# A change to a kernel

A Trainium2 kernel in Tile. Each change is traced through the code before it is run; then its result is given, and at the end why.

## The inputs

From the reference program:

~~~python
D_MODEL = 1024
BATCH = 1
SEQ = 512
DEPTH = 1
N_META = 16
NORM_EPS = 1e-6
SSM_WIDTH = D_MODEL // 2
SSM_GROUP = 16
SSM_GROUPS = SSM_WIDTH // SSM_GROUP
SSM_STATE = 64
ML_WIDTH = D_MODEL
ML_HEADS = 4
ML_HEAD_DIM = ML_WIDTH // ML_HEADS
ML_CHUNK = 64
ML_CONV = 4
ML_QKV_BLOCK = 4
PEER_HEADS = 8
PEER_NKEYS = 128
PEER_EXPERTS = PEER_NKEYS * PEER_NKEYS
PEER_TOPK = 16
PEER_QDIM = 256
PEER_HALF = PEER_QDIM // 2
PEER_TOKEN_BLOCK = 256
IN_COLS = SSM_WIDTH + 2 * ML_WIDTH + 2 * D_MODEL
kernel_name = "hybrid_s5_mlstm_peer_block"
~~~

The reference program's inputs, by name, type and shape:

~~~text
x: float32 [1, 512, 1024]
meta_tokens: float32 [16, 1024]
norm1_g: float32 [1, 1024]
w_in: float32 [1, 1024, 4608]
ssm_a_re: float32 [1, 32, 64]
ssm_a_im: float32 [1, 32, 64]
ssm_log_dt: float32 [1, 32]
ssm_b_re: float32 [1, 32, 64, 16]
ssm_b_im: float32 [1, 32, 64, 16]
ssm_c_re: float32 [1, 32, 16, 64]
ssm_c_im: float32 [1, 32, 16, 64]
ssm_d: float32 [1, 512]
ssm_w_glu: float32 [1, 512, 512]
ssm_b_glu: float32 [1, 512]
w_ssm_out: float32 [1, 512, 1024]
ml_conv_w: float32 [1, 4, 1024]
ml_conv_b: float32 [1, 1024]
ml_wq: float32 [1, 256, 4, 4]
ml_wk: float32 [1, 256, 4, 4]
ml_wv: float32 [1, 256, 4, 4]
ml_w_if: float32 [1, 3072, 8]
ml_b_if: float32 [1, 8]
ml_norm_g: float32 [1, 1024]
ml_skip: float32 [1, 1024]
w_ml_out: float32 [1, 1024, 1024]
w_out: float32 [1, 1024, 1024]
norm2_g: float32 [1, 1024]
peer_w_q: float32 [1, 1024, 2048]
peer_sub_keys: float32 [1, 8, 2, 128, 128]
peer_u: float32 [1, 16384, 1024]
peer_v: float32 [1, 16384, 1024]
final_norm_g: float32 [1024]
~~~

## The kernel

This version passes the check below. Parts that the changes do not touch are left out, as marked.

~~~python
import math
from contextlib import ExitStack
import numpy as np
import concourse.bass as bass
import concourse.tile as tile
from concourse import mybir
from concourse.masks import make_identity
from concourse._compat import with_exitstack
F32 = mybir.dt.float32
F32R = mybir.dt.float32r
BF16 = mybir.dt.bfloat16
I32 = mybir.dt.int32
U32 = mybir.dt.uint32
AF = mybir.ActivationFunctionType
OP = mybir.AluOpType
AX = mybir.AxisListType
PSUM = bass.MemoryType.PSUM
DRAM = bass.MemoryType.DRAM
P = 128
D = 1024
NK = D // P
NM = 16
S = 512
T = NM + S
NT = S // P
EPS = 1e-6
G = 32
NP_ = G // 2
CH = 16
L = 8
NC_ = T // L
NCR = S // L
H = 4
DH = 256
PH = 8
NKEY = 128
TOPK = 16
NSEG = 2 * PH
NEG = -3.0e38
CNT = [TOPK // (a + 1) for a in range(TOPK)]
NCAND = sum(CNT)
PAR = (("a_re", 16), ("a_im", 16), ("log_dt", 16), ("b_re", 256), ("b_im", 256), ("c_re", 256), ("c_im", 256),
       ("b_glu", 4), ("conv_w", 32), ("conv_b", 8), ("w_if", 192), ("mnorm_g", 8), ("skip", 8),
       ("wqkv", 192))
TWO_PI = 2.0 * math.pi
MAGIC = 12582912.0
def f32(ap):
    return ap.bitcast(F32)
@with_exitstack
def tile_hybrid_block(ctx: ExitStack, tc: tile.TileContext, a: dict, out: bass.AP, dbg: dict | None = None):
    nc = tc.nc
    V, A, PE, GP, SY = nc.vector, nc.scalar, nc.tensor, nc.gpsimd, nc.sync
    def dump(name, ap):
        if dbg is not None and name in dbg:
            SY.dma_start(dbg[name], ap)
    cst = ctx.enter_context(tc.tile_pool(name="cst", bufs=1))
    dram = ctx.enter_context(tc.tile_pool(name="dram", bufs=1, space=DRAM))
    ident = cst.tile([P, P], F32, name="ident")
    make_identity(nc, ident)
    def split(hi, lo, src, eng=V):
        A.activation(hi, src, AF.Copy)
        eng.tensor_tensor(lo, src, f32(hi), op=OP.subtract)
    def mm3(ps, lh, ll, rh, rl, first, last):
        PE.matmul(ps, lh, rh, start=first, stop=False)
        PE.matmul(ps, lh, rl, start=False, stop=False)
        return PE.matmul(ps, ll, rh, start=False, stop=last)
    def rsqrt_cols(pool, ms, n, tag):
        e = pool.tile([P, n], F32, name=f"{tag}e", tag=f"{tag}e")
        V.tensor_scalar(e, ms, EPS, None, op0=OP.add)
        s = pool.tile([P, n], F32, name=f"{tag}s", tag=f"{tag}s")
        A.activation(s, e, AF.Sqrt)
        r = pool.tile([P, n], F32, name=f"{tag}r", tag=f"{tag}r")
        V.reciprocal(r, s)
        t = pool.tile([P, n], F32, name=f"{tag}t", tag=f"{tag}t")
        V.tensor_tensor(t, r, r, op=OP.mult)
        V.tensor_tensor(t, t, e, op=OP.mult)
        V.tensor_scalar(t, t, -0.5, 1.5, op0=OP.mult, op1=OP.add)
        o = pool.tile([P, n], F32, name=f"{tag}o", tag=f"{tag}o")
        V.tensor_tensor(o, r, t, op=OP.mult)
        return o
    h2d = dram.tile([S, D], F32, name="h2d")
    x0 = cst.tile([P, D], F32, name="x0")
    xnp = ctx.enter_context(tc.tile_pool(name="xnp", bufs=4))
    xh, xl = front(tc, a, dbg, cst, dram, xnp, ident, h2d, x0, dump, split, mm3, rsqrt_cols)
    peer(tc, a, out, dbg, cst, dram, xh, xl, ident, h2d, x0, dump, split, mm3, rsqrt_cols)
def front(tc, a, dbg, cst, dram, xnp, ident, h2d, x0, dump, split, mm3, rsqrt_cols):
    nc = tc.nc
    V, A, PE, GP, SY = nc.vector, nc.scalar, nc.tensor, nc.gpsimd, nc.sync
    es = ExitStack()
    with es:
        lng = es.enter_context(tc.tile_pool(name="lng", bufs=1))
        wp = es.enter_context(tc.tile_pool(name="wp", bufs=2))
        sm = es.enter_context(tc.tile_pool(name="sm", bufs=1))
        ps = es.enter_context(tc.tile_pool(name="ps", bufs=4, space=PSUM))
        pt = es.enter_context(tc.tile_pool(name="pt", bufs=4, space=PSUM))
        phase = {}
        nblk = [0]
        def half(name, slot, shape=(P, 4, T), dt=F32):
            pool = phase["pool"] if slot[0] == "p" else lng
            return pool.tile(list(shape), dt, tag=slot, name=name)
        def pmm(name, shape=(P, 512)):
            return ps.tile(list(shape), F32, tag="mm", name=name)
        def ptr(name, shape=(P, 512)):
            return pt.tile(list(shape), F32, tag="tr", name=name)
        def quart(name, shape=(P, 2, T), dt=F32):
            return phase["q"].tile(list(shape), dt, tag="q", name=name)
        def wblock(src, name, nk=NK):
            raw = wp.tile([P, NK, P], F32, tag="wraw", name=f"{name}_w", bufs=2)
            SY.dma_start(raw[:, :nk], src)
            hi = wp.tile([P, NK, P], F32R, tag="whi", name=f"{name}_h")
            lo = wp.tile([P, NK, P], F32R, tag="wlo", name=f"{name}_l")
            nblk[0] += 1
            split(hi[:, :nk], lo[:, :nk], raw[:, :nk], GP if nblk[0] % 2 and nblk[0] > 12 else V)
            return hi, lo
        def small(name, shape, src=None, eng=None, dt=F32):
            t = sm.tile(list(shape), dt, name=name)
            if src is not None:
                (eng or GP).dma_start(t, src)
            return t
        def tt(o, x, y, op, eng=V):
            eng.tensor_tensor(o, x, y, op=op)
        p5 = ExitStack()
        g1x = half("g1x", "mix0", (P, 2, D))
        g1 = g1x[:, 0]
        xg = []
        for i in range(0, NT, 2):
            t = half(f"x{i}", f"xct{i // 2}", (P, 2, D))
            for j in range(2):
                (SY, A)[j].dma_start(t[:, j], a["x"][(i + j) * P:(i + j + 1) * P, :])
                xg.append(t[:, j])
        xg.insert(0, g1x[:NM, 1])
        A.dma_start(xg[0], a["meta"])
        A.dma_start(g1, a["g1"].to_broadcast([P, D]))
        par = sm.tile([P, sum(n for _, n in PAR)], F32, name="par")
        SY.dma_start(par, a["par"])
        pv, o = {}, 0
        for nm, n in PAR:
            pv[nm] = par[:, o:o + n]
            o += n
        lam_r, lam_i, ldt, bglu, convb, mng, msk = (pv[n] for n in (
            "a_re", "a_im", "log_dt", "b_glu", "conv_b", "mnorm_g", "skip"))
        b_r, b_i, c_r, c_i = (pv[n].rearrange("p (q c) -> p q c", c=CH) for n in ("b_re", "b_im", "c_re", "c_im"))
        convw = pv["conv_w"].rearrange("p (k j) -> p k j", j=4)
        wqkv = pv["wqkv"].rearrange("p (n k d) -> p n k d", n=6, d=4)
        wif = pv["w_if"].rearrange("p (k g) -> p k g", g=8)
        bif = small("bif", (H, 2), a["b_if"], A)
        phase["pool"] = p5.enter_context(tc.tile_pool(name="p5", bufs=1))
        s5p = half("s5p", "pE", (P, 8, NP_, CH))
        nc_i, bb_r, bb_i, bt = (s5p[:, n] for n in range(4))
        bmask = small("bmask", (P, 32, 4))
        GP.memset(bmask, 1.0)
        GP.affine_select(bmask, bmask, pattern=[[-4, 32], [0, 4]], compare_op=OP.is_ge, fill=0.0, base=0,
                         channel_multiplier=1)
        GP.affine_select(bmask, bmask, pattern=[[4, 32], [0, 4]], compare_op=OP.is_ge, fill=0.0, base=3,
                         channel_multiplier=-1)
        def blockdiag(o, n, b0, nb, eng=GP):
            sh = [P, nb, 32, 4]
            tt(o.rearrange("p b (n d) -> p b n d", d=4), wqkv[:, n, b0:b0 + nb].unsqueeze(2).to_broadcast(sh),
               bmask.unsqueeze(1).to_broadcast(sh), OP.mult, eng)
        wg = small("wg", (P, 16, 36))
        V.memset(wg, 0.0)
        pg = ptr("wgp", (P, 16, 8))
        bdt = []
        for n in range(3):
            if n < 2:
                t2 = half(f"bdt{n}", f"xmt{n}", (P, 2, NK, P))
            t = t2[:, n // 2]
            blockdiag(t, 3 + n, 0, NK)
            bdt.append(t)
        def sp(name, shape=(P, NP_)):
            return sm.tile(list(shape), F32, name=name)
        dts = sp("dts")
        A.activation(dts, ldt, AF.Exp)
        ar, th = sp("ar"), sp("th")
        tt(ar, lam_r, dts, OP.mult)
        tt(th, lam_i, dts, OP.mult)
        mag = sp("mag")
        A.activation(mag, ar, AF.Exp)
        nn = sp("nn")
        V.tensor_scalar(nn, th, 1.0 / TWO_PI, MAGIC, op0=OP.mult, op1=OP.add)
        V.tensor_scalar(nn, nn, MAGIC, None, op0=OP.subtract)
        r = sp("red")
        c1, c2 = 6.28125, float(np.float32(0.0019350051879882812))
        c3 = TWO_PI - c1 - c2
        V.scalar_tensor_tensor(r, nn, -c1, th, op0=OP.mult, op1=OP.add)
        V.scalar_tensor_tensor(r, nn, -c2, r, op0=OP.mult, op1=OP.add)
        V.scalar_tensor_tensor(r, nn, -c3, r, op0=OP.mult, op1=OP.add)
        PI_ = float(np.nextafter(np.float32(math.pi), np.float32(0)))
        V.tensor_scalar(r, r, PI_, -PI_, op0=OP.min, op1=OP.max)
        sn, cs, rab = sp("sn"), sp("cs"), sp("rab")
        A.activation(sn, r, AF.Sin)
        A.activation(rab, r, AF.Abs)
        V.tensor_scalar(rab, rab, -1.0, math.pi / 2, op0=OP.mult, op1=OP.add)
        A.activation(cs, rab, AF.Sin)
        pw_r, pw_i = sp("pw_r", (P, NP_, L + 1)), sp("pw_i", (P, NP_, L + 1))
        V.memset(pw_r[:, :, 0], 1.0)
        V.memset(pw_i[:, :, 0], 0.0)
        tt(pw_r[:, :, 1], mag, cs, OP.mult)
        tt(pw_i[:, :, 1], mag, sn, OP.mult)
        tmp = sp("ptmp", (P, NP_, 4))
        def cmul(o_r, o_i, x_r, x_i, y_r, y_i, t, eng=V):
            tt(o_r, x_r, y_r, OP.mult, eng)
            tt(t, x_i, y_i, OP.mult, eng)
            tt(o_r, o_r, t, OP.subtract, eng)
            tt(o_i, x_r, y_i, OP.mult, eng)
            tt(t, x_i, y_r, OP.mult, eng)
            tt(o_i, o_i, t, OP.add, eng)
        for n in (1, 2, 4):
            sh = [P, NP_, n]
            cmul(pw_r[:, :, n + 1:2 * n + 1], pw_i[:, :, n + 1:2 * n + 1], pw_r[:, :, 1:n + 1], pw_i[:, :, 1:n + 1],
                 pw_r[:, :, n:n + 1].to_broadcast(sh), pw_i[:, :, n:n + 1].to_broadcast(sh), tmp[:, :, :n])
        l2, t1, fr, fi, am1 = sp("l2"), sp("t1"), sp("fr"), sp("fi"), sp("am1")
        tt(l2, lam_r, lam_r, OP.mult)
        tt(t1, lam_i, lam_i, OP.mult)
        tt(l2, l2, t1, OP.add)
        V.reciprocal(l2, l2)
        V.tensor_scalar(am1, pw_r[:, :, 1], -1.0, None, op0=OP.add)
        tt(fr, am1, lam_r, OP.mult)
        tt(t1, pw_i[:, :, 1], lam_i, OP.mult)
        tt(fr, fr, t1, OP.add)
        tt(fr, fr, l2, OP.mult)
        tt(fi, pw_i[:, :, 1], lam_r, OP.mult)
        tt(t1, am1, lam_i, OP.mult)
        tt(fi, fi, t1, OP.subtract)
        tt(fi, fi, l2, OP.mult)
        sh = [P, NP_, CH]
        cmul(bb_r, bb_i, b_r, b_i, fr.unsqueeze(2).to_broadcast(sh), fi.unsqueeze(2).to_broadcast(sh), bt)
        ss = small("ss", (P, NT + 1))
        V.memset(ss, float(D))
        sqt = half("sqt", "mix1", (P, 2, D))
        for i in range(NT + 1):
            n = P if i else NM
            sq = sqt[:, i % 2]
            A.activation(sq[:n], xg[i][:n], AF.Square, scale=1.0 / math.sqrt(D), accum_out=ss[:n, i:i + 1])
        rstd = rsqrt_cols(sm, ss, NT + 1, "n1")
        xnh = [xnp.tile([P, 4, T], F32R, tag="xn", name=f"xnh{j}") for j in range(2)]
        xnl = [xnp.tile([P, 4, T], F32R, tag="xn", name=f"xnl{j}") for j in range(2)]
        for i in range(NT + 1):
            n = P if i else NM
            c0 = NM + (i - 1) * P if i else 0
            V.scalar_tensor_tensor(xg[i][:n], xg[i][:n], rstd[:n, i:i + 1], g1[:n], op0=OP.mult, op1=OP.mult)
            for j in range(2):
                p = ptr(f"xt{i}{j}", (P, 4, P))
                for k in range(4):
                    PE.transpose(p[:, k, :n], xg[i][:n, (4 * j + k) * P:(4 * j + k + 1) * P], ident[:n, :n])
                split(xnh[j][:, :, c0:c0 + n], xnl[j][:, :, c0:c0 + n], p[:, :, :n])
        def proj(hi, lo, ps_, rhs, nk=NK):
            for k in range(nk):
                rh, rl = rhs(k)
                mm3(ps_, hi[:, k], lo[:, k], rh, rl, k == 0, k == nk - 1)
        ut = half("ut", "mix1", (P, 4, L, NC_))
        ud = dram.tile([G * CH, L, NC_], F32, name="ud")
        for b in range(4):
            hi, lo = wblock(a["w_in"][b], f"wu{b}")
            for n0, n1 in ((0, 34), (34, NC_)):
                p = pmm(f"u{b}{n0}", (P, L, n1 - n0))
                proj(hi, lo, p, lambda k: [x[k // 4][:, k % 4, n0 * L:n1 * L].rearrange("p (c t) -> p t c", t=L)
                                           for x in (xnh, xnl)])
                A.copy(ut[:, b, :, n0:n1], p)
            SY.dma_start(ud[b * P:(b + 1) * P], ut[:, b])
        for b in range(NK):
            PE.matmul(pg[:, b], bdt[0][:, b], wif[:, b], start=True, stop=False)
            PE.matmul(pg[:, b], bdt[1][:, b], wif[:, 8 + b], start=False, stop=True)
            PE.matmul(pg[:, 8 + b], bdt[2][:, b], wif[:, 16 + b], start=True, stop=True)
        V.tensor_copy(wg[:, :, 0:4], pg[:, :, 0:4])
        V.tensor_copy(wg[:, :, 32:36], pg[:, :, 4:8])
        V.tensor_scalar(nc_i, c_i, -1.0, None, op0=OP.mult)
        w1 = [half(f"w1{x}", f"pA{x}", (P, NP_, L, CH)) for x in "ri"]
        l3 = [half(f"l3{x}", f"pC{x}", (P, NP_, L, CH)) for x in "ri"]
        sh = [P, NP_, CH]
        for j in range(L):
            e = L - 1 - j
            cmul(w1[0][:, :, j], w1[1][:, :, j], bb_r, bb_i, pw_r[:, :, e].unsqueeze(2).to_broadcast(sh),
                 pw_i[:, :, e].unsqueeze(2).to_broadcast(sh), s5p[:, 4 + j % 2 + 2 * (j >= 5)], V if j < 5 else GP)
        for j in range(L):
            tb2 = s5p[:, 6 + j % 2]
            x_r, x_i = pw_r[:, :, j + 1].unsqueeze(2).to_broadcast(sh), pw_i[:, :, j + 1].unsqueeze(2).to_broadcast(sh)
            tt(l3[0][:, :, j], c_r, x_r, OP.mult, GP)
            tt(tb2, c_i, x_i, OP.mult, GP)
            tt(l3[0][:, :, j], l3[0][:, :, j], tb2, OP.subtract, GP)
            tt(l3[1][:, :, j], c_r, x_i, OP.mult, GP)
            tt(tb2, nc_i, x_r, OP.mult, GP)
            tt(l3[1][:, :, j], tb2, l3[1][:, :, j], OP.subtract, GP)
        xmt = [half(f"xmt{j}", f"xmt{j}") for j in range(2)]
        xct = [half(f"xct{j}", f"xct{j}") for j in range(2)]
        def xmconv(b):
            hi, lo = wblock(a["w_in"][4 + b], f"wx{b}")
            xm, xc = xmt[b // 4][:, b % 4], xct[b // 4][:, b % 4]
            for h in range(2):
                p = pmm(f"xm{b}{h}", (P, T // 2))
                proj(hi, lo, p, lambda k: [x[k // 4][:, k % 4, h * 264:(h + 1) * 264] for x in (xnh, xnl)])
                A.copy(xm[:, h * 264:(h + 1) * 264], p)
            V.tensor_scalar(xc, xm, convw[:, b, 3:4], convb[:, b:b + 1], op0=OP.mult, op1=OP.add)
            for s_ in (1, 2, 3):
                V.scalar_tensor_tensor(xc[:, s_:], xm[:, :T - s_], convw[:, b, 3 - s_:4 - s_], xc[:, s_:],
                                       op0=OP.mult, op1=OP.add)
            sg = half(f"silu{b}", "mix0", (P, T))
            A.activation(sg, xc, AF.Sigmoid)
            tt(xc, xc, sg, OP.mult)
        for b in range(4):
            xmconv(b)
        l1 = [half(f"l1{x}", f"pB{x}", (P, NP_, P)) for x in "ri"]
        for x in range(2):
            for q in range(4):
                p = ptr(f"l1p{x}{q}", (P, 4, P))
                for k in range(4):
                    PE.transpose(p[:, k], w1[x][:, 4 * q + k].rearrange("p l c -> p (l c)"), ident)
                A.copy(l1[x][:, 4 * q:4 * q + 4], p)
        gkd = half("gk", "pF", (P, 4, NP_, 2, CH))
        gk, gd_ = gkd[:, 0], gkd[:, 1]
        GP.memset(gkd[:, 2:], 0.0)
        for g in range(2):
            for x, c_ in enumerate((c_r, nc_i)):
                GP.tensor_copy(gkd[g * 64:(g + 1) * 64, 2 + x, :, g], c_[g * 64:(g + 1) * 64])
        A.dma_start(gd_.rearrange("p q g c -> p (q g c)"), a["ssm_d"].to_broadcast([P, G * CH]))
        for g in range(2):
            GP.affine_select(gd_[:, :, g], gd_[:, :, g], pattern=[[0, NP_], [-1, CH]], compare_op=OP.is_equal, fill=0.0,
                             base=-(L - 1) * CH, channel_multiplier=1)
        ug = half("ug", "mix1", (P, G, NC_))
        for t_ in range(L):
            (SY, A)[t_ % 2].dma_start(ug[t_ * CH:(t_ + 1) * CH], ud[:, t_, :].rearrange("(g c) n -> c g n", c=CH))
        vs = half("vs", "pE", (P, NC_, 2, NP_))
        for x in range(2):
            for q0, q1 in ((0, 7), (7, 14), (14, 16)):
                p = ptr(f"v{x}{q0}", (P, 7, NC_))
                for pr in range(q0, q1):
                    for g in range(2):
                        PE.matmul(p[g * 64:(g + 1) * 64, pr - q0], l1[x][:, pr, g * 64:(g + 1) * 64], ug[:, 2 * pr + g],
                                  start=True, stop=True)
                A.copy(vs[:, :, x, q0:q1].rearrange("p n q -> p q n"), p[:, :q1 - q0])
        gp_ = ptr("gk", (P, NP_, 2, CH))
        for b in range(4, NK):
            for pr in range(4 * (b - 4), 4 * (b - 3)):
                for x in range(2):
                    PE.matmul(gp_[:, pr], w1[x][:, pr].rearrange("p l c -> p (l c)"), gkd[:, 2 + x, pr],
                              start=x == 0, stop=x == 1)
            xmconv(b)
        tt(gk, gp_, gd_, OP.add)
        l2t = [half(f"l2t{j}", f"pD{j}", (P, G // 2, L, CH)) for j in range(2)]
        for j in range(2):
            V.memset(l2t[j], 0.0)
        for t_ in range(L):
            n = CH * (t_ + 1)
            for j in range(2):
                SY.dma_start(l2t[j][0:n, :, t_], gk[P - n:P, 8 * j:8 * j + 8].rearrange("p q g c -> p (q g) c"))
        st = half("st", "pBi", (P, NC_ - 1, 2, NP_))
        a8r = pw_r[:, :, L].unsqueeze(1).to_broadcast([P, 2, NP_])
        a8i = sp("a8i", (P, 2, NP_))
        V.tensor_scalar(a8i[:, 0], pw_i[:, :, L], -1.0, None, op0=OP.mult)
        V.tensor_copy(a8i[:, 1], pw_i[:, :, L])
        V.tensor_copy(st[:, 0], vs[:, 0])
        sc1, sc2 = sp("sc1", (P, 2, NP_)), sp("sc2", (P, 2, NP_))
        for n in range(1, NC_ - 1):
            tt(sc1, a8r, st[:, n - 1], OP.mult)
            tt(sc2[:, 0], a8i[:, 0], st[:, n - 1, 1], OP.mult)
            tt(sc2[:, 1], a8i[:, 1], st[:, n - 1, 0], OP.mult)
            tt(sc1, sc1, vs[:, n], OP.add)
            tt(st[:, n], sc1, sc2, OP.add)
        ys = half("ys", "pBr", (P, G, NCR))
        for q in range(2):
            for par in range(2):
                p = ptr(f"y{q}{par}", (P, 8, NCR))
                s_ = slice(par * 64, (par + 1) * 64)
                for i in range(8):
                    g = 16 * q + 2 * i + par
                    PE.matmul(p[:, i], l2t[g // 16][:, g % 16].rearrange("p l c -> p (l c)"), ug[:, g, 2:],
                              start=True, stop=False)
                    for x in range(2):
                        PE.matmul(p[:, i], l3[x][s_, g // 2].rearrange("p l c -> p (l c)"), st[s_, 1:, x, g // 2],
                                  start=False, stop=x == 1)
                A.copy(ys[:, 16 * q:16 * q + 16].rearrange("p (i r) n -> p r i n", r=2)[:, par], p)
        yd = dram.tile([L, G, CH, NCR], F32, name="yd")
        yt = half("yt", "pAr", (P, 4, L, NCR))
        for t_ in range(L):
            (SY, A)[t_ % 2].dma_start(yd[t_].rearrange("g c n -> c g n"), ys[t_ * CH:(t_ + 1) * CH])
        for t_ in range(L):
            (SY, A)[t_ % 2].dma_start(yt[:, :, t_], yd[t_].rearrange("(q g) c n -> (g c) q n", q=4))
        mix = [half(f"mix{j}", f"mix{j}", (P, 4, S)) for j in range(2)]
        for b in range(NK):
            hi, lo = wblock(a["w_in"][20 + b], f"wgs{b}")
            p = pmm(f"gs{b}")
            proj(hi, lo, p, lambda k: [x[k // 4][:, k % 4, NM:] for x in (xnh, xnl)])
            A.activation(mix[b // 4][:, b % 4], p, AF.Sigmoid)
        dump("ys_pre", yt)
        yg = half("yg", "pCr", (P, 4, S))
        A.activation(yg, yt.rearrange("p q l n -> p q (l n)"), AF.Gelu_apprx_tanh)
# ... lines 387 to 390 left out
        for b in range(4):
            hi, lo = wblock(a["w_glu"][b], f"wglu{b}", 4)
            p = pmm(f"glu{b}")
            proj(hi, lo, p, lambda k: [ygh[:, k], ygl[:, k]], 4)
            sg = half(f"sglu{b}", ("pBr", "pBi")[b % 2], (P, S))
            A.activation(sg, p, AF.Sigmoid, bias=bglu[:, b:b + 1])
            tt(yg[:, b], yg[:, b], sg, OP.mult)
            split(y2h[:, b], y2l[:, b], yg[:, b])
        dump("ys_glu", yg)
        for b in range(NK):
            hi, lo = wblock(a["w_ssm_out"][b], f"wso{b}", 4)
            p = pmm(f"so{b}", (P, L, NCR))
            proj(hi, lo, p, lambda k: [y2h[:, k], y2l[:, k]], 4)
            mv = mix[b // 4][:, b % 4].rearrange("p (n l) -> p l n", l=L)
            tt(mv, p, mv, OP.mult)
        p5.close()
        pm_ = ExitStack()
        phase["pool"] = pm_.enter_context(tc.tile_pool(name="pmh", bufs=2, reuse_waits="tile"))
        phase["q"] = pm_.enter_context(tc.tile_pool(name="pmq", bufs=13, reuse_waits="tile"))
        zs_ = {}
        def zgate(h):
            zs = quart(f"zs{h}", (P, NT, DH))
            for kk in range(2):
                hi, lo = wblock(a["w_in"][12 + 2 * h + kk], f"wz{h}{kk}")
                p = pmm(f"z{h}{kk}")
                proj(hi, lo, p, lambda k: [x[k // 4][:, k % 4, NM:] for x in (xnh, xnl)])
                zt = quart(f"zt{h}{kk}", (P, S))
                A.activation(zt, p, AF.Sigmoid)
                p = ptr(f"zp{h}{kk}", (P, NT, P))
                for i in range(NT):
                    PE.transpose(p[:, i], zt[:, i * P:(i + 1) * P], ident)
                A.copy(zs[:, :, kk * P:(kk + 1) * P], p)
            zs_[h] = zs
        qk_, v_ = {}, {}
        def queries(h):
# ... lines 426 to 429 left out
            for kk in range(2):
                b = 2 * h + kk
                src = xct[b // 4][:, b % 4]
                p = pmm(f"q{h}{kk}")
                PE.matmul(p, bd[:, 0, kk], src[:, NM:], start=True, stop=True)
                A.copy(qt[:, kk, NM:], p)
                p = pmm(f"k{h}{kk}")
                PE.matmul(p, bd[:, 1, kk], src[:, NM:], start=True, stop=True)
                V.tensor_copy(kt[:, kk, NM:], p)
                p = ptr(f"km{h}{kk}", (P, NM))
                PE.matmul(p, bd[:, 1, kk], src[:, :NM], start=True, stop=True)
                V.tensor_copy(kt[:, kk, :NM], p)
            qk_[h] = qt, kt
        def values(h):
# ... lines 444 to 446 left out
            vm = phase["q"].tile([NM, DH + 1], F32, tag="vm", name=f"vm{h}", bufs=H)
            V.memset(vt[:, :, DH:], 1.0)
            V.memset(vm[:, DH:], 1.0)
            for i in range(-1, NT):
                n = P if i >= 0 else NM
                c0 = NM + i * P if i >= 0 else 0
                p = ptr(f"v{h}{i}", (P, DH))
                for kk in range(2):
                    b = 2 * h + kk
                    PE.matmul(p[:n, kk * P:(kk + 1) * P], xmt[b // 4][:, b % 4, c0:c0 + n], bd[:, 0, kk],
                              start=True, stop=True)
                V.tensor_copy(vt[:, i, :DH] if i >= 0 else vm[:, :DH], p[:n])
            v_[h] = vt, vm
        rwa, rwb = half("rwa", "pm", (H, 4, T)), half("rwb", "pm", (H, 4, T))
        li, xf, e_, y_ = (rwa[:, n] for n in range(4))
        y2_, z_, lf = (rwb[:, n] for n in range(3))
        amu = phase["q"].tile([H, T], F32, tag="amu", name="amu", bufs=1)
        for h in range(2):
            c = slice(h * 264, (h + 1) * 264)
            p = ptr(f"gate{h}", (36, 264))
            for k in range(16):
                src = (xct if k < 8 else xmt)[(k % 8) // 4][:, k % 4, c]
                PE.matmul(p, wg[:, k], src, start=k == 0, stop=k == 15)
            A.activation(li[:, c], p[0:H], AF.Identity, bias=bif[:, 0:1])
# ... lines 471 to 474 left out
        queries(0)
        V.tensor_scalar(xf, xf, bif[:, 1:2], None, op0=OP.add)
        A.activation(e_, xf, AF.Abs)
        A.activation(e_, e_, AF.Exp, scale=-1.0)
        V.tensor_scalar(y_, e_, 2.0, None, op0=OP.add)
        V.reciprocal(y_, y_)
        tt(y_, y_, e_, OP.mult)
        tt(y2_, y_, y_, OP.mult)
        V.tensor_scalar(z_, y2_, 1.0 / 15, None, op0=OP.mult)
        for n in (13, 11, 9, 7, 5, 3):
            V.scalar_tensor_tensor(z_, z_, 1.0 / n, y2_, op0=OP.add, op1=OP.mult)
        V.scalar_tensor_tensor(z_, z_, 1.0, y_, op0=OP.add, op1=OP.mult)
        V.tensor_scalar(xf, xf, 0.0, None, op0=OP.min)
        V.scalar_tensor_tensor(lf, z_, -2.0, xf, op0=OP.mult, op1=OP.add)
        rst, fl, mr = e_, y_, y2_
        V.memset(rst, 1.0)
        ST = [0] + [NM + i * P for i in range(NT)] + [T]
        for s0 in ST[:-1]:
            V.memset(rst[:, s0:s0 + 1], 0.0)
        V.tensor_tensor_scan(fl, rst, lf, 0.0, op0=OP.mult, op1=OP.add)
        V.tensor_tensor_scan(mr, lf, li, 0.0, op0=OP.add, op1=OP.max)
# ... lines 496 to 501 left out
        A.activation(em, mr, AF.Exp, scale=-1.0)
# ... lines 503 to 506 left out
        def slot(j, i):
            return i * (i + 1) // 2 + j if j >= 0 else 10 + i
# ... lines 509 to 523 left out
        sel = phase["q"].tile([H, H, P], F32, tag="sel", name="sel", bufs=1)
        GP.memset(sel, 1.0)
        GP.affine_select(sel, sel, pattern=[[-1, H], [0, P]], compare_op=OP.is_equal, fill=0.0, base=0,
                         channel_multiplier=1)
        cmask = small("cmask", (P, P))
        GP.memset(cmask, 0.0)
        GP.affine_select(cmask, cmask, pattern=[[1, P]], compare_op=OP.is_ge, fill=-1.0e30, base=0,
                         channel_multiplier=-1)
        gm = [half(f"gm{j}", f"xmt{j}", (P, 4, S)) for j in range(2)]
        def gmgate(b):
            hi, lo = wblock(a["w_in"][28 + b], f"wgm{b}")
            p = pmm(f"gm{b}")
            proj(hi, lo, p, lambda k: [x[k // 4][:, k % 4, NM:] for x in (xnh, xnl)])
            A.activation(gm[b // 4][:, b % 4], p, AF.Sigmoid)
        OFF = [0, 512, 896, 1152]
        for h in range(H):
# ... lines 540 to 568 left out
            dn = sm.tile([P, NT], F32, tag="dn", name=f"dn{h}", bufs=2)
# ... lines 570 to 579 left out
            hss = sm.tile([P, NT], F32, tag="hss", name=f"hss{h}", bufs=2)
# ... lines 581 to 597 left out
        phase["pool"] = es.enter_context(tc.tile_pool(name="pe", bufs=1, reuse_waits="tile"))
# ... lines 599 to 615 left out
        def wout(c, slots):
            got = []
            for n in range(2):
                th = half(f"woh{c}{n}", slots[2 * n], (P, 4, 512), F32R)
                tl = half(f"wol{c}{n}", slots[2 * n + 1], (P, 4, 512), F32R)
                for m in range(2):
                    raw = wp.tile([P, 2, 512], F32, tag="wraw", name=f"wo{c}{n}{m}", bufs=2)
                    SY.dma_start(raw, a["w_out"][c, 2 * n + m])
                    split(th[:, 2 * m:2 * m + 2], tl[:, 2 * m:2 * m + 2], raw, V)
                got += [(th[:, k], tl[:, k]) for k in range(4)]
            return got
# ... lines 627 to 634 left out
        for c, slots in ((0, ("xct0", "xct1", "mix0", "xmt0")), (1, ("pA0", "pA1", "pB0", "pB1"))):
            wo = wout(c, slots)
            if c == 1:
                g2 = wp.tile([P, D], F32, tag="wraw", name="g2", bufs=2)
                A.dma_start(g2, a["g2"].to_broadcast([P, D]))
                xh = [xnp.tile([P, 4, S], F32R, tag="xn", name=f"x2h{j}") for j in range(2)]
                xl = [xnp.tile([P, 4, S], F32R, tag="xn", name=f"x2l{j}") for j in range(2)]
            for i in range(NT):
# ... lines 643 to 651 left out
                ss = sm.tile([P, 1], F32, tag="ss2", name=f"ss2{i}", bufs=2)
# ... lines 653 to 663 left out
def peer(tc, a, out, dbg, cst, dram, xh, xl, ident, h2d, x0, dump, split, mm3, rsqrt_cols):
    nc = tc.nc
    V, A, PE, GP, SY = nc.vector, nc.scalar, nc.tensor, nc.gpsimd, nc.sync
    NTD = NT - 1
    SD = NTD * P
    TB = 32
    JB = 4
    RA = 6
    NSP = 44
    SP_ = [j for j in range(NKEY) if j * NSP // NKEY != (j - 1) * NSP // NKEY]
    LATER = [j for j in range(NKEY) if j not in SP_]
    PACE = 3
    def tt(o, x, y, op, eng=V):
        eng.tensor_tensor(o, x, y, op=op)
    es = ExitStack()
    with es:
        pool = es.enter_context(tc.tile_pool(name="pp", bufs=1, reuse_waits="tile"))
        up = es.enter_context(tc.tile_pool(name="up", bufs=2, reuse_waits="tile"))
        hps = es.enter_context(tc.tile_pool(name="hps", bufs=2, space=PSUM))
        gd = dram.tile([SD // TB, P, NKEY, TB], F32, name="gd")
        ad = dram.tile([len(SP_), P, SD], F32, name="ad")
        acts = {}
        def load(j, eng):
            raw = up.tile([P, NK, P], F32, tag="uraw", name=f"u{j}", bufs=3)
            SY.dma_start(raw, a["ut"][j])
            hi = up.tile([P, NK, P], F32R, tag="uhi", name=f"uh{j}", bufs=3)
            lo = up.tile([P, NK, P], F32R, tag="ulo", name=f"ul{j}", bufs=3)
            split(hi, lo, raw, eng)
            return hi, lo
        def hidden(j, k0=0, k1=NK, eng=V):
            if k0 == 0:
                acts[j] = *load(j, eng), hps.tile([P, SD], F32, tag="h", name=f"h{j}")
            hi, lo, p = acts[j]
            for k in range(k0, k1):
                mm3(p, hi[:, k], lo[:, k], xh[k // 4][:, k % 4, P:], xl[k // 4][:, k % 4, P:], k == 0, k == NK - 1)
            if k1 == NK:
                acts[j] = up.tile([P, SD], F32, tag="act", name=f"act{j}", bufs=RA + 3)
                A.activation(acts[j], p, AF.Gelu_apprx_tanh)
                if j in SP_:
                    SY.dma_start(ad[SP_.index(j)], acts.pop(j))
        e0 = pool.tile([P, P], I32, name="e0")
        w0 = pool.tile([P, P], F32, name="w0")
        rp = ExitStack()
        rm = rp.enter_context(tc.tile_pool(name="rm", bufs=1, reuse_waits="tile"))
        mp = rp.enter_context(tc.tile_pool(name="mp", bufs=2, space=PSUM))
        rq = ExitStack()
        rw = rq.enter_context(tc.tile_pool(name="rq", bufs=2, reuse_waits="tile"))
        sv = [rm.tile([P, PH, 2, TOPK], F32, name=f"sv{i}") for i in range(NT)]
        si = [rm.tile([P, PH, 2, TOPK], U32, name=f"si{i}") for i in range(NT)]
        iot = rm.tile([P, P], F32, name="iot")
        GP.iota(iot, pattern=[[1, P]], base=0, channel_multiplier=0, allow_small_or_imprecise_dtypes=True)
        def top16(vals, idx, src, tmp):
            V.max(vals[:, 0:8], src)
            V.max_index(idx[:, 0:8], vals[:, 0:8], src)
            V.match_replace(tmp, in_to_replace=vals[:, 0:8], in_values=src, imm_value=NEG)
            V.max(vals[:, 8:16], tmp)
            V.max_index(idx[:, 8:16], vals[:, 8:16], tmp)
        for s_ in range(NSEG):
            raw = rw.tile([P, NK, P], F32, tag="qraw", name=f"wq{s_}")
            SY.dma_start(raw, a["w_q"][s_])
            hi = rw.tile([P, NK, P], F32R, tag="qhi", name=f"wqh{s_}")
            lo = rw.tile([P, NK, P], F32R, tag="qlo", name=f"wql{s_}")
            split(hi, lo, raw)
            p = mp.tile([P, S], F32, tag="mm", name=f"q{s_}")
            for k in range(NK):
                mm3(p, hi[:, k], lo[:, k], xh[k // 4][:, k % 4], xl[k // 4][:, k % 4], k == 0, k == NK - 1)
            qt = rw.tile([P, S], F32, tag="qt", name=f"qt{s_}")
            A.copy(qt, p)
            ky = rw.tile([P, P], F32, tag="ky", name=f"ky{s_}")
            GP.dma_start(ky, a["keys"][:, s_])
            sc = mp.tile([P, NT, P], F32, tag="sc", name=f"sc{s_}")
            for i in range(NT):
                PE.matmul(sc[:, i], qt[:, i * P:(i + 1) * P], ky, start=True, stop=True)
            for i in range(NT):
                tmp = rw.tile([P, P], F32, tag="tk", name=f"tk{s_}{i}")
                top16(sv[i][:, s_ // 2, s_ % 2], si[i][:, s_ // 2, s_ % 2], sc[:, i], tmp)
        rq.close()
        rw = rp.enter_context(tc.tile_pool(name="rw", bufs=2, reuse_waits="tile"))
        prs = {}
        def pairs_of(i, eng=GP):
            sf = rw.tile([P, PH, 2, TOPK], F32, tag="sf", name=f"sf{i}")
            V.tensor_copy(sf, si[i])
            V.tensor_scalar(sf[:, :, 0], sf[:, :, 0], float(NKEY), None, op0=OP.mult)
            cand = rw.tile([P, PH, NCAND], F32, tag="cand", name=f"cand{i}")
            cide = rw.tile([P, PH, NCAND], F32, tag="cide", name=f"cide{i}")
# ... lines 749 to 762 left out
            cs = rw.tile([P, PH, TOPK], F32, tag="cs", name=f"cs{i}")
            ci = rw.tile([P, PH, TOPK], U32, tag="ci", name=f"ci{i}")
            for h in range(PH):
                tmp = rw.tile([P, P], F32, tag="tk", name=f"tkc{i}{h}")
                top16(cs[:, h], ci[:, h], cand[:, h], tmp[:, :NCAND])
                yield
            cf = rw.tile([P, PH, TOPK], F32, tag="cf", name=f"cf{i}")
            V.tensor_copy(cf, ci)
            ef = rw.tile([P, PH, TOPK], F32, tag="ef", name=f"ef{i}")
            eqs = []
            for h in range(PH + 2):
                if h >= 2:
                    V.tensor_reduce(ef[:, h - 2], eqs[h - 2], axis=AX.X, op=OP.add)
                if h < PH:
                    sh = [P, TOPK, NCAND]
                    eq = rw.tile([P, TOPK, NCAND], F32, tag="eq", name=f"eq{i}{h}", bufs=3)
# ... lines 779 to 783 left out
            w = w0.rearrange("p (h k) -> p h k", h=PH) if i == 0 else rw.tile([P, PH, TOPK], F32, tag="gw", name=f"gw{i}")
# ... lines 785 to 787 left out
            sm_ = rw.tile([P, PH], F32, tag="sm_", name=f"sm_{i}")
# ... lines 789 to 792 left out
        def gates(i, beside):
            ef, w = prs[i]
            p = mp.tile([P, 2, P], F32, tag="tr", name=f"et{i}")
            PE.transpose(p[:, 0], ef.rearrange("p h k -> p (h k)"), ident)
            PE.transpose(p[:, 1], w.rearrange("p h k -> p (h k)"), ident)
            ei = rw.tile([P, 2, P], I32, tag="ei", name=f"ei{i}")
            V.tensor_copy(ei[:, 0], p[:, 0])
            wt = rw.tile([P, 3, P], F32, tag="wt", name=f"wt{i}")
# ... lines 801 to 804 left out
            for b in range(P // TB):
                stg = rw.tile([P, NKEY, TB], F32, tag="stg", name=f"stg{i}{b}")
                for q in range(TB // 4):
                    c = slice(b * TB + q * 4, b * TB + q * 4 + 4)
                    sh = [P, 4, P]
                    o1 = rw.tile(sh, F32, tag="o1", name=f"o1{i}{b}{q}", bufs=4)
                    o2 = rw.tile(sh, F32, tag="o2", name=f"o2{i}{b}{q}", bufs=4)
# ... lines 812 to 819 left out
                    p = mp.tile([P, 4, P], F32, tag=("mm", "sc", "tr")[q % 3], name=f"gp{i}{b}{q}")
# ... lines 821 to 826 left out
        def ready(j):
            if j in SP_:
                acts[j] = up.tile([P, SD], F32, tag="act", name=f"acl{j}", bufs=RA + 3)
                SY.dma_start(acts[j], ad[SP_.index(j)])
            else:
                hidden(j)
# ... lines 833 to 835 left out
        def fill(n):
            done[0] += n
            while todo and (len(SP_) * 4 - len(todo)) * whole < done[0] * len(SP_) * 4:
                j, h = todo.pop(0)
                hidden(j, 2 * h, 2 * h + 2, GP)
# ... lines 841 to 851 left out
        vp = es.enter_context(tc.tile_pool(name="vp", bufs=2, reuse_waits="tile"))
        acc = es.enter_context(tc.tile_pool(name="acc", bufs=1, space=PSUM))
        op_ = [acc.tile([P, D], F32, name=f"o{i}") for i in range(NTD)]
        hsl = pool.tile([P, P], F32, name="hsl")
        ac0 = pool.tile([P, D], F32, name="ac0")
        pace = []
        def after(ins, j):
            if j >= 0:
                tc.add_manual_dep(ins.ins, pace[j].ins.name, mybir.DependencyInfo(
                    mybir.DependencyClass.Sync, mybir.DependencyReason.SCHED_ONLY), reason="pace of the gathers")
        def gather(s_):
            g = vp.tile([P, D], F32, tag="gt", name=f"g{s_}", bufs=6)
# ... lines 864 to 866 left out
            if s_ < P:
                jk = vp.tile([P, D], BF16, tag="jk", name=f"jk{s_}", bufs=1)
# ... lines 869 to 877 left out
        for j in range(NKEY):
            if j + RA < NKEY:
                ready(j + RA)
            if j % JB == 0:
                gin = vp.tile([P, SD // TB, JB, TB], F32, tag="gin", name=f"gi{j}")
                SY.dma_start(gin, gd[:, :, j:j + JB].rearrange("b i j t -> i b j t"))
            w = vp.tile([P, SD], F32, tag="w", name=f"w{j}", bufs=3)
            raw = vp.tile([P, D], F32, tag="vraw", name=f"v{j}", bufs=4)
            SY.dma_start(raw, a["v"].rearrange("(i j) d -> i j d", j=NKEY)[:, j])
            vh = vp.tile([P, D], F32R, tag="vhi", name=f"vh{j}", bufs=3)
            vl = vp.tile([P, D], F32R, tag="vlo", name=f"vl{j}", bufs=3)
            split(vh, vl, raw)
            tt(w.rearrange("p (b t) -> p b t", t=TB), gin[:, :, j % JB], acts.pop(j).rearrange("p (b t) -> p b t", t=TB), OP.mult)
            wh = vp.tile([P, SD], F32R, tag="wh", name=f"wh{j}", bufs=3)
            wl = vp.tile([P, SD], F32R, tag="wl", name=f"wl{j}", bufs=3)
# ... lines 893 to 901 left out
        gf = pool.tile([P, D], F32, name="gf")
        SY.dma_start(gf, a["gf"].to_broadcast([P, D]))
        fin = es.enter_context(tc.tile_pool(name="fin", bufs=1, reuse_waits="tile"))
        hr = [fin.tile([P, D], F32, name=f"hr{i}") for i in range(NT)]
        for i in range(NT):
            SY.dma_start(hr[i], h2d[i * P:(i + 1) * P])
        for i in range(NT):
            y = hr[i]
            tt(y, ac0 if i == 0 else op_[i - 1], y, OP.add)
            sq = vp.tile([P, D], F32, tag="vraw", name=f"sq3{i}", bufs=4)
            ss = fin.tile([P, 1], F32, tag="ss3", name=f"ss3{i}", bufs=2)
# ... lines 913 to 919 left out
    def blocks(w):
        k, n = w.shape
        return c(w.reshape(k // P, P, n // P, P).transpose(2, 1, 0, 3))
    def cols(v):
        return c(v.reshape(-1, P).T)
    def pairs(v):
        return c(v.reshape(NP_, 2, 64, -1).transpose(1, 2, 0, 3).reshape(P, NP_, -1))
# ... lines 927 to 957 left out
def kernel(**inputs):
    import concourse.bacc as bacc
    from concourse.bass_utils import run_bass_kernel_spmd
    nc = bacc.Bacc("TRN2", target_bir_lowering=False, num_devices=1)
    arrays = {f"in_{k}": v for k, v in prepare(inputs).items()}
    aps = {k[3:]: nc.dram_tensor(k, v.shape, mybir.dt.from_np(v.dtype), kind="ExternalInput").ap()
           for k, v in arrays.items()}
    out = nc.dram_tensor("out", (S, D), F32, kind="ExternalOutput").ap()
    with tile.TileContext(nc) as tc:
        tile_hybrid_block(tc, aps, out)
    r = run_bass_kernel_spmd(nc, [arrays], core_ids=[0])
    return r.results[0]["out"].reshape(1, S, D)
~~~

## The check

Each version is built for the chip and then run in the instruction-level simulator with its race detector on. The run must end, and the outputs must be finite and agree with the reference within bounds. A version can fail by a data race, a semaphore race, a deadlock, NaN or inf, wrong values, a read of memory that it has not written, or a refusal by the build. The simulator fills memory that was never written with NaN and refuses most reads of bytes that still belong to an earlier tile. Tile gives a tile its slot at its first write; tiles of one tag take their slots in the order in which the code first writes them, while other ready work may be reordered; a deadlock over slots is found when the kernel is built. The race detector takes semaphore waits and drains, with what follows from them, as order. Queue order serves between TensorE's matmuls and transposes, except in the row-tile case below; on another engine it does not order a compute instruction's write after an earlier compute instruction's read, whatever the distance. It also counts as data races, when nothing orders them, two engines on one PSUM bank and 32-partition quadrant, reads included; two matmuls from different row tiles of one tiling mode into one bank and quadrant; and two Pool instructions in which different Q7 cores both read or both write the same 16 partitions, the cores being counted from each operand's start partition. A wait on an engine's compute instruction covers its earlier compute instructions. Most reads of SBUF or PSUM bytes last written under another tensor's name are refused, padding included.

## Change 1, to the kernel above

~~~diff
--- before.py
+++ after.py
@@ -167,6 +167,10 @@
             t = t2[:, n // 2]
             blockdiag(t, 3 + n, 0, NK)
             bdt.append(t)
+        for b in range(NK):
+            PE.matmul(pg[:, b], bdt[0][:, b], wif[:, b], start=True, stop=False)
+            PE.matmul(pg[:, b], bdt[1][:, b], wif[:, 8 + b], start=False, stop=True)
+            PE.matmul(pg[:, 8 + b], bdt[2][:, b], wif[:, 16 + b], start=True, stop=True)
         def sp(name, shape=(P, NP_)):
             return sm.tile(list(shape), F32, name=name)
         dts = sp("dts")
@@ -258,14 +262,32 @@
                                            for x in (xnh, xnl)])
                 A.copy(ut[:, b, :, n0:n1], p)
             SY.dma_start(ud[b * P:(b + 1) * P], ut[:, b])
-        for b in range(NK):
-            PE.matmul(pg[:, b], bdt[0][:, b], wif[:, b], start=True, stop=False)
-            PE.matmul(pg[:, b], bdt[1][:, b], wif[:, 8 + b], start=False, stop=True)
-            PE.matmul(pg[:, 8 + b], bdt[2][:, b], wif[:, 16 + b], start=True, stop=True)
         V.tensor_copy(wg[:, :, 0:4], pg[:, :, 0:4])
         V.tensor_copy(wg[:, :, 32:36], pg[:, :, 4:8])
         V.tensor_scalar(nc_i, c_i, -1.0, None, op0=OP.mult)
-        w1 = [half(f"w1{x}", f"pA{x}", (P, NP_, L, CH)) for x in "ri"]
+        phr, phi = (half(f"ph{x}", f"pA{x}", (P, 2, NP_, NC_)) for x in "ri")
+        phs = (phr[:, 0], phi[:, 0])
+        rho, sct = phr[:, 1], phi[:, 1]
+        V.memset(phs[0][:, :, 0], 1.0)
+        V.memset(phs[1][:, :, 0], 0.0)
+        for p in phs:
+            V.memset(p[:, :, NC_ - 1], 0.0)
+        un = sp("un", (P, 4, NP_))
+        t2 = sp("t2")
+        x_r, x_i = cs, sn
+        for n in range(3):
+            o_r, o_i = (phs[0][:, :, 1], phs[1][:, :, 1]) if n == 2 else (un[:, 2 * n], un[:, 2 * n + 1])
+            cmul(o_r, o_i, x_r, x_i, x_r, x_i, t2)
+            x_r, x_i = o_r, o_i
+        for n in (1, 2, 4, 8, 16, 32):
+            sh = [P, NP_, n]
+            cmul(*(p[:, :, n + 1:2 * n + 1] for p in phs), *(p[:, :, 1:n + 1] for p in phs),
+                 *(p[:, :, n:n + 1].to_broadcast(sh) for p in phs), sct[:, :, :n])
+        m8 = sp("m8")
+        A.activation(m8, ar, AF.Exp, scale=float(L))
+        V.tensor_copy(rho, m8.unsqueeze(2).to_broadcast([P, NP_, NC_]))
+        V.memset(rho[:, :, 0], 0.0)
+        w1 = [half(f"w1{x}", s_, (P, NP_, L, CH)) for x, s_ in (("r", "xct1"), ("i", "xmt1"))]
         l3 = [half(f"l3{x}", f"pC{x}", (P, NP_, L, CH)) for x in "ri"]
         sh = [P, NP_, CH]
         for j in range(L):
@@ -281,9 +303,11 @@
             tt(l3[1][:, :, j], c_r, x_i, OP.mult, GP)
             tt(tb2, nc_i, x_r, OP.mult, GP)
             tt(l3[1][:, :, j], tb2, l3[1][:, :, j], OP.subtract, GP)
-        xmt = [half(f"xmt{j}", f"xmt{j}") for j in range(2)]
-        xct = [half(f"xct{j}", f"xct{j}") for j in range(2)]
+        xmt, xct = [], []
         def xmconv(b):
+            if b % 4 == 0:
+                xmt.append(half(f"xmt{b // 4}", f"xmt{b // 4}"))
+                xct.append(half(f"xct{b // 4}", f"xct{b // 4}"))
             hi, lo = wblock(a["w_in"][4 + b], f"wx{b}")
             xm, xc = xmt[b // 4][:, b % 4], xct[b // 4][:, b % 4]
             for h in range(2):
@@ -297,10 +321,8 @@
             sg = half(f"silu{b}", "mix0", (P, T))
             A.activation(sg, xc, AF.Sigmoid)
             tt(xc, xc, sg, OP.mult)
-        for b in range(4):
-            xmconv(b)
         l1 = [half(f"l1{x}", f"pB{x}", (P, NP_, P)) for x in "ri"]
-        for x in range(2):
+        def l1part(x):
             for q in range(4):
                 p = ptr(f"l1p{x}{q}", (P, 4, P))
                 for k in range(4):
@@ -316,10 +338,27 @@
         for g in range(2):
             GP.affine_select(gd_[:, :, g], gd_[:, :, g], pattern=[[0, NP_], [-1, CH]], compare_op=OP.is_equal, fill=0.0,
                              base=-(L - 1) * CH, channel_multiplier=1)
+        gp_ = ptr("gk", (P, NP_, 2, CH))
+        def gkpart(b):
+            for pr in range(8 * b, 8 * b + 8):
+                for x in range(2):
+                    PE.matmul(gp_[:, pr], w1[x][:, pr].rearrange("p l c -> p (l c)"), gkd[:, 2 + x, pr],
+                              start=x == 0, stop=x == 1)
+        for b in range(4):
+            xmconv(b)
+            (l1part, gkpart)[b // 2](b % 2)
+        tt(gk, gp_, gd_, OP.add)
         ug = half("ug", "mix1", (P, G, NC_))
         for t_ in range(L):
             (SY, A)[t_ % 2].dma_start(ug[t_ * CH:(t_ + 1) * CH], ud[:, t_, :].rearrange("(g c) n -> c g n", c=CH))
-        vs = half("vs", "pE", (P, NC_, 2, NP_))
+        l2t = [half(f"l2t{j}", f"pD{j}", (P, G // 2, L, CH)) for j in range(2)]
+        for j in range(2):
+            V.memset(l2t[j], 0.0)
+        for t_ in range(L):
+            n = CH * (t_ + 1)
+            for j in range(2):
+                SY.dma_start(l2t[j][0:n, :, t_], gk[P - n:P, 8 * j:8 * j + 8].rearrange("p q g c -> p (q g) c"))
+        vs = half("vs", "pE", (P, 2, NP_, NC_))
         for x in range(2):
             for q0, q1 in ((0, 7), (7, 14), (14, 16)):
                 p = ptr(f"v{x}{q0}", (P, 7, NC_))
@@ -327,60 +366,54 @@
                     for g in range(2):
                         PE.matmul(p[g * 64:(g + 1) * 64, pr - q0], l1[x][:, pr, g * 64:(g + 1) * 64], ug[:, 2 * pr + g],
                                   start=True, stop=True)
-                A.copy(vs[:, :, x, q0:q1].rearrange("p n q -> p q n"), p[:, :q1 - q0])
-        gp_ = ptr("gk", (P, NP_, 2, CH))
+                A.copy(vs[:, x, q0:q1], p[:, :q1 - q0])
+        rt = half("rt", "pF", (P, 2, NP_, NC_))
+        sct2 = half("sct2", "pBr", (P, NP_, NC_))
+        def turn(o, v, sg):
+            for x, e_, t in ((0, V, sct), (1, GP, sct2)):
+                tt(o[:, x], v[:, x], phs[0], OP.mult, e_)
+                tt(t, v[:, 1 - x], phs[1], OP.mult, e_)
+                tt(o[:, x], o[:, x], t, OP.add if (x == 0) == (sg < 0) else OP.subtract, e_)
+        turn(rt, vs, -1)
+        for x in range(2):
+            V.tensor_tensor_scan(vs[:, x].rearrange("p q n -> p (q n)"), rho.rearrange("p q n -> p (q n)"),
+                                 rt[:, x].rearrange("p q n -> p (q n)"), 0.0, op0=OP.mult, op1=OP.add)
+        st = half("st", "pBi", (P, 2, NP_, NC_))
+        turn(st, vs, 1)
         for b in range(4, NK):
-            for pr in range(4 * (b - 4), 4 * (b - 3)):
-                for x in range(2):
-                    PE.matmul(gp_[:, pr], w1[x][:, pr].rearrange("p l c -> p (l c)"), gkd[:, 2 + x, pr],
-                              start=x == 0, stop=x == 1)
             xmconv(b)
-        tt(gk, gp_, gd_, OP.add)
-        l2t = [half(f"l2t{j}", f"pD{j}", (P, G // 2, L, CH)) for j in range(2)]
-        for j in range(2):
-            V.memset(l2t[j], 0.0)
-        for t_ in range(L):
-            n = CH * (t_ + 1)
-            for j in range(2):
-                SY.dma_start(l2t[j][0:n, :, t_], gk[P - n:P, 8 * j:8 * j + 8].rearrange("p q g c -> p (q g) c"))
-        st = half("st", "pBi", (P, NC_ - 1, 2, NP_))
-        a8r = pw_r[:, :, L].unsqueeze(1).to_broadcast([P, 2, NP_])
-        a8i = sp("a8i", (P, 2, NP_))
-        V.tensor_scalar(a8i[:, 0], pw_i[:, :, L], -1.0, None, op0=OP.mult)
-        V.tensor_copy(a8i[:, 1], pw_i[:, :, L])
-        V.tensor_copy(st[:, 0], vs[:, 0])
-        sc1, sc2 = sp("sc1", (P, 2, NP_)), sp("sc2", (P, 2, NP_))
-        for n in range(1, NC_ - 1):
-            tt(sc1, a8r, st[:, n - 1], OP.mult)
-            tt(sc2[:, 0], a8i[:, 0], st[:, n - 1, 1], OP.mult)
-            tt(sc2[:, 1], a8i[:, 1], st[:, n - 1, 0], OP.mult)
-            tt(sc1, sc1, vs[:, n], OP.add)
-            tt(st[:, n], sc1, sc2, OP.add)
         ys = half("ys", "pBr", (P, G, NCR))
+        mix = [half("mix0", "mix0", (P, 4, S))]
+        def gsgate(b, beside=None):
+            hi, lo = wblock(a["w_in"][20 + b], f"wgs{b}")
+            p = pmm(f"gs{b}")
+            for k in range(NK):
+                mm3(p, hi[:, k], lo[:, k], xnh[k // 4][:, k % 4, NM:], xnl[k // 4][:, k % 4, NM:], k == 0, k == NK - 1)
+                if beside:
+                    beside(k)
+            A.activation(mix[b // 4][:, b % 4], p, AF.Sigmoid)
         for q in range(2):
             for par in range(2):
-                p = ptr(f"y{q}{par}", (P, 8, NCR))
+                yp = ptr(f"y{q}{par}", (P, 8, NCR))
                 s_ = slice(par * 64, (par + 1) * 64)
-                for i in range(8):
+                def ypart(i):
                     g = 16 * q + 2 * i + par
-                    PE.matmul(p[:, i], l2t[g // 16][:, g % 16].rearrange("p l c -> p (l c)"), ug[:, g, 2:],
+                    PE.matmul(yp[:, i], l2t[g // 16][:, g % 16].rearrange("p l c -> p (l c)"), ug[:, g, 2:],
                               start=True, stop=False)
                     for x in range(2):
-                        PE.matmul(p[:, i], l3[x][s_, g // 2].rearrange("p l c -> p (l c)"), st[s_, 1:, x, g // 2],
+                        PE.matmul(yp[:, i], l3[x][s_, g // 2].rearrange("p l c -> p (l c)"), st[s_, x, g // 2, 1:NC_ - 1],
                                   start=False, stop=x == 1)
-                A.copy(ys[:, 16 * q:16 * q + 16].rearrange("p (i r) n -> p r i n", r=2)[:, par], p)
+                gsgate(2 * q + par, ypart)
+                A.copy(ys[:, 16 * q:16 * q + 16].rearrange("p (i r) n -> p r i n", r=2)[:, par], yp)
         yd = dram.tile([L, G, CH, NCR], F32, name="yd")
         yt = half("yt", "pAr", (P, 4, L, NCR))
         for t_ in range(L):
             (SY, A)[t_ % 2].dma_start(yd[t_].rearrange("g c n -> c g n"), ys[t_ * CH:(t_ + 1) * CH])
         for t_ in range(L):
             (SY, A)[t_ % 2].dma_start(yt[:, :, t_], yd[t_].rearrange("(q g) c n -> (g c) q n", q=4))
-        mix = [half(f"mix{j}", f"mix{j}", (P, 4, S)) for j in range(2)]
-        for b in range(NK):
-            hi, lo = wblock(a["w_in"][20 + b], f"wgs{b}")
-            p = pmm(f"gs{b}")
-            proj(hi, lo, p, lambda k: [x[k // 4][:, k % 4, NM:] for x in (xnh, xnl)])
-            A.activation(mix[b // 4][:, b % 4], p, AF.Sigmoid)
+        mix.append(half("mix1", "mix1", (P, 4, S)))
+        for b in range(4, NK):
+            gsgate(b)
         dump("ys_pre", yt)
         yg = half("yg", "pCr", (P, 4, S))
         A.activation(yg, yt.rearrange("p q l n -> p q (l n)"), AF.Gelu_apprx_tanh)
~~~

### Trace

1. The hunks, in order.
 - (a) The 24 `pg` matmuls move up to just after `blockdiag`. They use PSUM tag `tr`, `bdt` and `wif`.
 - (b) New `phr`/`phi` go on `pAr`/`pAi`, with views `phs`, `rho` and `sct`. New small tiles are `un`, `t2` and `m8`. `w1` moves to tags `xct1`/`xmt1`.
 - (c) `xmt`/`xct` become lists filled at b = 0 and b = 4.
 - (d) `l1part`, `gkpart` and `gp_` interleave with `xmconv(0..3)`. `gk` and `l2t` move ahead of `vs`.
 - (e) `vs` becomes `(P, 2, NP_, NC_)`. `rt` goes on `pF`, `sct2` on `pBr` and `st` on `pBi`. The 64-step recurrence becomes turn, scan, turn.
 - (f) `gsgate` interleaves with `ypart`, and `mix1` is allocated later.

2. Hunk (a): are all inputs of the moved matmuls written? `bdt[0]` is bdt0[:, 0], `bdt[1]` is bdt1[:, 0] and `bdt[2]` is bdt1[:, 1], all written by `blockdiag` above. `wif` is part of `par`, loaded by `SY.dma_start(par, a["par"])`. For b = 0, `pg[:, 0]` starts, accumulates and stops before `pg[:, 8]` starts. The Trainium skill's PSUM page says a start clears bits, not data, over the bank and the written quadrants, and the closed group adds nothing further. b = 3 and b = 7 repeat this.

3. Does the early `pg` starve tag `tr`? It holds one of four banks until the two `V.tensor_copy(wg...)` reads, while ten `xt` tiles pass through. Those copies need only the `pg` matmuls and the `wg` memset, neither of which needs an `xt` tile. Even an `xt` tile that takes pg's bank waits on work that does not wait on it. No cycle.

4. Hunk (b), phase table. The indices run 0 to 65. The memsets give column 0 (1 and 0) and column 65 (0). The squaring loop starts from `cs, sn`: n = 0 writes `un[:, 0]`, `un[:, 1]` (angle 2θ), n = 1 writes `un[:, 2]`, `un[:, 3]` (4θ), and n = 2 writes column 1 (8θ). Doubling then writes 2; 3–4; 5–8; 9–16; 17–32; 33–64. Columns 0 to 65 are all written, and each step reads only columns already present. The starred generators expand to o_r, o_i, x_r, x_i, y_r, y_i, and `sct[:, :, :n]` is written before it is read. No output overlaps an input.

5. `rho` is exp(8·ar) in every column, then 0 in column 0. `ar` is not rewritten after its product. `m8.unsqueeze(2).to_broadcast(...)` matches [P, 16, 66].

6. Sizes and tags. `phr` is 2·16·66·4 = 8448 bytes against w1's 8192. `rt` adds 256 bytes to `pF`, and `st` has 2112 floats against l1i's 2048 and the old 2080. `w1` needs 8192 bytes in a slot that already holds 4·528·4 = 8448. The small tiles gain `un`, `t2`, `m8` and lose `a8i`, `sc1`, `sc2`. Growth is small and the total cannot be formed.

7. Does `w1` in `xct1`/`xmt1` deadlock with its neighbours? Order on xct1: x2, w1r, xct1; x2 is last read by the transposes before `ut`. Order on xmt1: bdt1, w1i, xmt1; bdt1 is last read by the moved `pg` matmuls. The last readers of w1 are `gkpart(0)` and `gkpart(1)`, called after `xmconv(2)` and `xmconv(3)`. The next owner is created by `if b % 4 == 0` at b = 4, after them. Calls for b = 0..3 touch only xmt0 and xct0. Had the old list been kept, xmt1 would exist earlier, but the first write would still be at b = 4.

8. Hunk (d): `(l1part, gkpart)[b // 2](b % 2)` gives l1part(0), l1part(1), gkpart(0), gkpart(1). The last two cover pr 0–7 and 8–15, so all of `gp_` is written. `gkd[:, 2:]` and `gd_` are prepared above the loop. `tt(gk, gp_, gd_)` follows, then the memsets and DMAs fill `l2t`. These DMAs are the last readers of the gk tile, so `rt` on `pF` can follow.

9. Hunk (e), layout. `A.copy(vs[:, x, q0:q1], p[:, :q1 - q0])` fills q 0–6, 7–13 and 14–15 with 66 columns each, so `vs` is complete. The previous owner s5p has its last readers in the l3 and gkd work on Pool.

10. Is the rotation the same recurrence? The old one is st[n] = a8·st[n-1] + vs[n], with a8 = m8·e^{iφ}. With `sg = -1`, x = 0 uses add (v0c + v1s) and x = 1 uses subtract (v1c − v0s): multiplication by e^{-iφn}. With `sg = 1` the choices swap: v0c − v1s and v1c + v0s. The scan computes rho·state + rt over 1056 flat elements, and rho = 0 at each column 0 restarts each q. Column 0 gives vs[0], column 1 gives m8·R0 + r1, column 64 the last state used. Column 65 has phase 0 and is not read by `ypart`. The identity holds.

11. Vector and Pool share `vs`: Vector's x = 0 reads vs[:, 1] as well, and Pool's x = 1 reads vs[:, 0]. The x = 0 scan overwrites vs[:, 0] while Pool may still be reading. Tile records that write-after-read and the read of rt[:, 1] and puts semaphores there. Scratch is separate: `sct` for Vector, `sct2` for Pool. Pool's operands are all SBUF from partition 0, so each Q7 core stays on its own 16 partitions.

12. Tags: `sct2` follows l1r on `pBr`, and `ys` follows `sct2`. The last sct2 access is in `turn(st, vs, 1)`, before the first ys copy. `st` follows l1i, which the v matmuls have finished with. `yt` takes `pAr` after the last use of phr. No new owner precedes an old reader.

13. Accuracy: does the table's magnitude drift matter? A phase error cancels between the two turns up to the lag, but a magnitude error δ in cs + i·sn grows as 8(n + k)δ. With δ near 3e-8 and n + k ≤ 128 that is about 3e-5 on the late chunks. The top-16 choices could flip near ties at that size, though swapped candidates then have nearly equal scores. The bounds are not printed, so a small doubt remains. No growth toward inf: the phases stay near 1 and rho is a decay if `a_re` is negative, as the old recurrence needed too.

14. Hunk (f): k = 0..7 calls `ypart(0..7)`, eight groups for eight slots. `yp` and gsgate's `p` lie in different banks, so the open gate group is not cleared by ypart's starts. Within yp each group closes before the next. One `par` uses one 64-row half, so no two row tiles of one mode meet in one bank. `st[s_, x, g // 2, 1:NC_ - 1]` is columns 1–64, the old indices, on the same start partition as `l3[s_]`.

15. `gsgate` 0–3 writes mix0 after the last silu tile. mix1 is first written at b = 4, after all `ug` reads. `mix` has both entries before the `w_ssm_out` loop. The block order keeps `nblk` at 12 before the first gate. Lines 387 to 390 are left out; their tile tags are unseen.

16. Weighing: no fault was found. The riskiest new access is the scan overwriting `vs` under Pool's reads, closed by Tile's dependency between the scan and `turn(rt, vs, -1)`. The slot handover of w1 closes at `if b % 4 == 0`. What remains is the rounding in step 13. The forecast is that the version passes.

Verdict before the run: it passes the check (chance of passing: 84 in 100).

### Result

The version passed the check.

## Why change 1 passed

A near version read memory that it had not written, or went out of bounds:

~~~text
RuntimeError: Attempt to read data for sbuf tensor phi_551 (id: 60) accessed memory that's partially uninitialized
~~~

From that version to this one:

~~~diff
--- before.py
+++ after.py
@@ -271,4 +271,6 @@
         V.memset(phs[0][:, :, 0], 1.0)
         V.memset(phs[1][:, :, 0], 0.0)
+        for p in phs:
+            V.memset(p[:, :, NC_ - 1], 0.0)
         un = sp("un", (P, 4, NP_))
         t2 = sp("t2")
~~~

The easiest place to break is column 65 of the phase table. `NC_ = T // L` is 528 // 8 = 66, so `phs[0]` and `phs[1]` have columns 0 to 65. Two memsets fill column 0 and the third squaring fills column 1. The doubling with n = 1, 2, 4, 8, 16, 32 fills column 2 up to `2 * n` = 64, and nothing there reaches 65.

`turn` multiplies by the full `phs[0]` and `phs[1]`, column 65 included. What keeps this right is `V.memset(p[:, :, NC_ - 1], 0.0)` over both. The near version lacks just that loop, and its message reports a partly uninitialized read of `phi_551`, the tile behind `phs[1]`. The rule is the check's: a version can fail by a read of memory that it has not written, as the near one did.

`phr` had the same hole. `phi` was likely read first because the `phs[1]` product writes scratch, while the `phs[0]` product writes `rt`, which must wait for the slot `pF`.

Not reading column 65 in `ypart` would not have excused the hole. The scan runs flat over 1056 elements, so column 65's state meets `rho` = 0 at the next column 0, and zero times NaN is NaN (not run). With zeros in the table, `rt` there is zero for finite `vs` and the restart is sound.

On a chip. No chip run of this version is shown, and a pass in the simulator leaves that open.

The trace in hindsight. Step 4 decided it: it counted the doubling to 64, noted the separate memset of column 65, and so closed the hole that the near version ran into. Step 10 is false in "Column 65 has phase 0": both table entries there are 0, which is magnitude zero, whereas phase 0 would be 1 and 0. Step 10 also left out that this column's state enters the next restart multiplied by zero. Step 16 ranked the `vs` overwrite as riskiest, while the near run shows the fragile place to be column 65. The pass settles, for this check, the rounding doubt of step 13 and the slot handovers of steps 7 and 12. Step 15 noted lines 387 to 390 as unseen, and the pass shows no fault from them under this check.

To carry over. When a table is built by doubling and then read whole, count the last column written against the last column read, here 64 against 65, even where the final consumer skips the remainder.
